# A change to a kernel

A Trainium2 kernel in Tile. Each change is traced through the code before it is run; then its result is given, and at the end why.

## The inputs

From the reference program:

~~~python
D_MODEL = 1024
BATCH = 1
SEQ = 1024
DEPTH = 2
N_MIXERS = 2
PLE_DIM = 256
CONV_DIM = D_MODEL
CONV_WIDTH = 31
HEAD_DIM = 64
HEADS_PER_GROUP = 8
DILATION_GROUPS = ((128, 1), (512, 4), (2048, 16))
N_GROUPS = len(DILATION_GROUPS)
QKV_DIM = N_GROUPS * HEADS_PER_GROUP * HEAD_DIM
ATTN_OUT_DIM = HEADS_PER_GROUP * HEAD_DIM
BLOCK = 128
ROPE_THETA = 500000.0
ROT_DIM = HEAD_DIM // 4
EPS = 1e-6
NEG_INF = -1e30
N_CONV_LAYERS = (DEPTH + 1) // 2
N_ATTN_LAYERS = DEPTH // 2
OUT_SCALE = (2.0 * DEPTH) ** -0.5
PLE_SCALE = 0.5
DEPTH_2 = 1
GRID_W = 64
NA_HEADS = 8
NA_HEAD_DIM = 64
NA_WIDTH = NA_HEADS * NA_HEAD_DIM
NA_ROWS = 8
NA_COLS = 16
RET_HEADS = 4
RET_QK_DIM = 64
RET_V_DIM = 2 * RET_QK_DIM
RET_QK_WIDTH = RET_HEADS * RET_QK_DIM
RET_V_WIDTH = RET_HEADS * RET_V_DIM
RET_CHUNK = 128
ROPE_BASE = 10000.0
MIX_WIDTH = NA_WIDTH + RET_V_WIDTH
IN_WIDTH = 3 * NA_WIDTH + 2 * RET_QK_WIDTH + 2 * RET_V_WIDTH
D_FF = 4 * D_MODEL
NEG = -1e30
F32 = jnp.float32
def setup_inputs(seed=0):
    out = dict(first_inputs(seed))
    for name, value in second_inputs(seed + 1).items():
        if name != "x":
            out[name + "_2"] = value
    return out
def setup_inputs(seed=0):
    import zlib
    import numpy as np
    out = dict(_drawn_inputs(seed))
    spreads = {}
    factors = {'norm_g': 8.0,
     'conv_dw_b': 6.37,
     'conv_ln_g': 8.0,
     'conv_ln_b': 8.0,
     'attn_q_norm': 8.0,
     'attn_k_norm': 8.0,
     'ple_norm_g': 64.0,
     'na_rpb_2': 200.0,
     'ret_norm_gain_2': 51.17,
     'norm_mix_2': 10.303,
     'norm_mlp_2': 51.744,
     'norm_final_2': 19.182}
    for name, (base, spread) in spreads.items():
        noise = np.random.default_rng([zlib.crc32(name.encode()), seed]).standard_normal(out[name].shape)
        drawn = base * np.exp(spread * noise) if base else spread * noise
        out[name] = __import__('jax').numpy.asarray(drawn.astype(out[name].dtype))
    for name, factor in factors.items():
        out[name] = (out[name] * factor).astype(out[name].dtype)
    return out
~~~

## The kernel

This version passes the check below. Parts that the changes do not touch are left out, as marked.

~~~python
import math
from contextlib import ExitStack
import numpy as np
import concourse.bass as bass
import concourse.tile as tile
from concourse import mybir
from concourse.masks import make_identity
F32 = mybir.dt.float32
FR = mybir.dt.float32r
BF = mybir.dt.bfloat16
I32 = mybir.dt.int32
AF = mybir.ActivationFunctionType
ALU = mybir.AluOpType
AX = mybir.AxisListType
PSUM = bass.MemoryType.PSUM
P = 128
S = 1024
D = 1024
KT = D // P
NT = S // P
EPS = 1e-6
NEG = -1e30
TAPS = 31
PAD = TAPS - 1
POOL_TAPS = 11
W_SIZE = 1024
W_PAIRS = 5
V_LG, V_LB, V_DB, N_VEC = range(4)
G_N0, G_P0, G_N1, G_P1, G_MIX, G_MLP, G_FIN = range(7)
class Kern:
    def __init__(self, tc, A):
        self.tc, self.nc, self.A = tc, tc.nc, A
        self.uid = 0
        self.dma_rr = 0
    def nm(self, s):
        self.uid += 1
        return f"{s}_{self.uid}"
    def pool(self, ctx, name, side=None, space=None, bufs=1):
        kw = dict(name=name, bufs=bufs, reuse_waits="tile")
        if side is not None:
            kw["side"] = side
        if space is not None:
            kw["space"] = space
        return ctx.enter_context(self.tc.tile_pool(**kw))
    def t(self, pool, shape, dt, tag, bufs=1):
        return pool.tile(shape, dt, tag=tag, name=self.nm(tag), bufs=bufs)
    def split(self, hi, lo, src, hi_eng="act", lo_eng="dve"):
        nc = self.nc
        if hi_eng == "act":
            nc.scalar.activation(hi, src, AF.Copy)
        elif hi_eng == "dve":
            nc.vector.tensor_copy(hi, src)
        else:
            nc.gpsimd.tensor_copy(hi, src)
        eng = nc.vector if lo_eng == "dve" else nc.gpsimd
        eng.tensor_tensor(out=lo, in0=src, in1=hi.bitcast(F32), op=ALU.subtract)
    def mm(self, *shape):
        return self.t(self.psm, list(shape) or [P, 512], F32, "mm", 2)
    def tr(self, *shape):
        return self.t(self.psm, list(shape) or [P, 4, P], F32, "tr", 2)
    def split_ps(self, hi, lo, src, scale=1.0):
        self.nc.scalar.activation(hi, src, AF.Copy, scale=scale)
        if scale == 1.0:
            self.nc.vector.tensor_tensor(out=lo, in0=src, in1=hi.bitcast(F32), op=ALU.subtract)
        else:
            self.nc.vector.scalar_tensor_tensor(out=lo, in0=src, scalar=scale, in1=hi.bitcast(F32),
                                                op0=ALU.mult, op1=ALU.subtract)
    def wpieces(self, src, kt, n, hi_eng="act", lo_eng="dve"):
        nc = self.nc
        per = W_SIZE // n
        got = []
        for k0 in range(0, kt, per):
            kk = min(per, kt - k0)
            st = self.t(self.wpool, [P, W_SIZE], F32, "ws", 2)
            nc.sync.dma_start(st[:, : kk * n], src[:, k0 * n : (k0 + kk) * n])
            pool, bufs = self.wpool, W_PAIRS
            if self.w_turn >= W_PAIRS:
                pool, bufs = self.wmore, self.n_more
            self.w_turn = (self.w_turn + 1) % (W_PAIRS + self.n_more)
            hi = self.t(pool, [P, W_SIZE], FR, "wh", bufs)
            lo = self.t(pool, [P, W_SIZE], FR, "wl", bufs)
            self.split(hi[:, : kk * n], lo[:, : kk * n], st[:, : kk * n], hi_eng, lo_eng)
            for k in range(kk):
                got.append((hi[:, k * n : (k + 1) * n], lo[:, k * n : (k + 1) * n]))
        return got
    def mm3(self, out, stat, mov, first, last):
        nc = self.nc
        (sh, sl), (mh, ml) = stat, mov
        nc.tensor.matmul(out, sh, mh, start=first, stop=False)
        nc.tensor.matmul(out, sh, ml, start=False, stop=False)
        nc.tensor.matmul(out, sl, mh, start=False, stop=last)
    def more_weights(self, ctx, n):
        self.n_more, self.w_turn = n, 0
        self.wmore = self.pool(ctx, self.nm("wmore"), side="left") if n else None
    def rstd(self, pool, ssq, n, width, tag="rstd"):
        nc = self.nc
        r = self.t(pool, [P, n], F32, tag, 4)
        nc.gpsimd.tensor_scalar(out=r, in0=ssq, scalar1=1.0 / width, scalar2=EPS, op0=ALU.mult, op1=ALU.add)
        nc.gpsimd.tensor_tensor(out=r, in0=r, in1=self.mhalf[:, :n], op=ALU.pow)
        return r
    def gain(self, pool, n, bufs=2):
        g = self.t(pool, [P, D], F32, "gain", bufs)
        self.nc.scalar.dma_start(g, self.A["gains"][n : n + 1, :].to_broadcast([P, D]))
        return g
    def normed(self, pool, x, gain, bufs=2):
        nc = self.nc
        junk = self.t(pool, [P, D], BF, "junk", 1)
        ssq = self.t(pool, [P, 1], F32, "ssq", 4)
        nc.scalar.activation(junk, x, AF.Square, accum_out=ssq)
        r = self.rstd(pool, ssq, 1, D, "rx")
        h = self.t(pool, [P, D], F32, "h", bufs)
        nc.vector.scalar_tensor_tensor(out=h, in0=x, scalar=r, in1=gain, op0=ALU.mult, op1=ALU.mult)
        return h
    def turn(self, h, hi, lo):
        nc = self.nc
        kt = h.shape[1] // P
        for k0 in range(0, kt, 4):
            kk = min(4, kt - k0)
            pt = self.tr()
            for k in range(kk):
                nc.tensor.transpose(pt[:, k, :], h[:, (k0 + k) * P : (k0 + k + 1) * P], self.ident)
            self.split_ps(hi(k0, kk), lo(k0, kk), pt[:, :kk, :])
    def full_dst(self, T, i):
        def g(k, kk):
            return T[:, k, i * P : (i + 1) * P] if kk == 1 else T[:, k : k + kk, i * P : (i + 1) * P]
        return g
    def tile_dst(self, T):
        def g(k, kk):
            return T[:, k, :] if kk == 1 else T[:, k : k + kk, :]
        return g
    def newH(self):
        return (self.t(self.hpool, [P, KT, S], FR, "Hh"), self.t(self.hpool, [P, KT, S], FR, "Hl"))
    def norm_into(self, pool, x, H, i, gain):
        h = self.normed(pool, x, gain)
        self.turn(h, self.full_dst(H[0], i), self.full_dst(H[1], i))
    def setup(self, ctx):
        nc, A = self.nc, self.A
        c = self.pool(ctx, "const", side="left")
        self.cpool = c
        self.ident = self.t(c, [P, P], F32, "ident")
        make_identity(nc, self.ident)
        self.vec = self.t(c, [P, N_VEC * 8], F32, "vec")
        nc.sync.dma_start(self.vec, A["vec"])
        self.wpool = self.pool(ctx, "w", side="left")
        self.hpool = self.pool(ctx, "H", side="right")
        self.psm = self.pool(ctx, "psm", space=PSUM)
        self.mhalf = self.t(c, [P, 16], F32, "mhalf")
        nc.gpsimd.memset(self.mhalf, -0.5)
def ple_proj(K, l, pp, pl):
    nc, A = K.nc, K.A
    w = [K.wpieces(A["ple_w_proj"][l, n], 2, 512) for n in range(2)]
    for i in range(NT):
        pi = K.t(pl, [P, 256], F32, "p", 2)
        nc.sync.dma_start(pi, A["p"][l, i * P : (i + 1) * P, :])
        ph = K.t(pl, [P, 2, P], FR, "ph", 2)
        pq = K.t(pl, [P, 2, P], FR, "pq", 2)
        K.turn(pi, K.tile_dst(ph), K.tile_dst(pq))
        for n in range(2):
            out = K.mm()
            for k in range(2):
                K.mm3(out, (ph[:, k, :], pq[:, k, :]), w[n][k], k == 0, k == 1)
            o = K.t(pl, [P, 512], F32, "sig", 3)
            nc.scalar.activation(o, out, AF.Copy)
            nc.sync.dma_start(pp[l][i * P : (i + 1) * P, n * 512 : (n + 1) * 512], o)
def layer0_segment(K, x_in, x1, x2, pp, zt, sg):
    with ExitStack() as ctx:
        K.more_weights(ctx, 3)
        pl = K.pool(ctx, "l0", side="right")
        ps = K.pool(ctx, "ps0", space=PSUM)
        conv_part(K, x_in, zt, sg, pp, pl, ps)
        return conv_out_part(K, x_in, zt, sg, pp, x1, x2, pl, ps)
def conv_part(K, x_in, zt, sg, pp, pl, ps):
    nc, A = K.nc, K.A
    H = K.newH()
    gn = K.gain(pl, G_N0)
    for i in range(NT):
        xi = K.t(pl, [P, D], F32, "x", 3)
        (nc.sync if i % 2 else nc.scalar).dma_start(xi, x_in[i * P : (i + 1) * P, :])
        K.norm_into(pl, xi, H, i, gn)
    dw = K.t(pl, [P, 8 * TAPS], F32, "dw")
    nc.scalar.dma_start(dw, A["dw"])
    def chan_gemm(w, n):
        out = K.mm()
        for k in range(KT):
            c = slice(n * 512, (n + 1) * 512)
            K.mm3(out, w[k], (H[0][:, k, c], H[1][:, k, c]), k == 0, k == KT - 1)
        return out
    ys = {}
    def ab(m):
        wb = K.wpieces(A["conv_w_in"][8 + m], KT, P)
        wa = K.wpieces(A["conv_w_in"][m], KT, P)
        y = K.t(pl, [P, PAD + S], F32, "y", 4)
        ys[m] = y
        nc.gpsimd.memset(y[:, :PAD], 0.0)
        for n in range(2):
            pb = chan_gemm(wb, n)
            sb = K.t(pl, [P, 512], F32, "sig", 3)
            nc.scalar.activation(sb, pb, AF.Sigmoid)
            pa = chan_gemm(wa, n)
            nc.vector.tensor_tensor(out=y[:, PAD + n * 512 : PAD + (n + 1) * 512], in0=pa, in1=sb, op=ALU.mult)
    def conv(m):
        y = ys.pop(m)
        acc = K.t(ps, [P, S], F32, "acc", 2)
        zp = K.t(pl, [P, S], F32, "pp", 2)
        nv = TAPS - POOL_TAPS
        for j in range(nv, TAPS):
            wj = dw[:, m * TAPS + j : m * TAPS + j + 1]
            if j == nv:
                nc.scalar.activation(zp, y[:, j : j + S], AF.Copy, scale=wj)
            else:
                tmp = K.t(pl, [P, S], F32, "x", 3)
                nc.scalar.activation(tmp, y[:, j : j + S], AF.Copy, scale=wj)
                nc.gpsimd.tensor_tensor(out=zp, in0=zp, in1=tmp, op=ALU.add)
        for j in range(nv):
            wj = dw[:, m * TAPS + j : m * TAPS + j + 1]
            if j == 0:
                nc.vector.tensor_scalar(out=acc, in0=y[:, j : j + S], scalar1=wj,
                                        scalar2=K.vec[:, V_DB * 8 + m : V_DB * 8 + m + 1],
                                        op0=ALU.mult, op1=ALU.add)
            else:
                nc.vector.scalar_tensor_tensor(out=acc, in0=y[:, j : j + S], scalar=wj, in1=acc,
                                               op0=ALU.mult, op1=ALU.add)
        nc.vector.tensor_tensor(out=zp, in0=acc, in1=zp, op=ALU.add)
        nc.sync.dma_start(zt[m], zp)
    def gate(m):
        w = K.wpieces(A["conv_w_in"][16 + m], KT, P)
        for n in range(2):
            pg = chan_gemm(w, n)
            g = K.t(pl, [P, 512], F32, "sig", 3)
            nc.scalar.activation(g, pg, AF.Silu)
            nc.sync.dma_start(sg[m][:, n * 512 : (n + 1) * 512], g)
    todo = [(ab, m) for m in range(8)] + [(gate, m) for m in range(8)] + [(lambda l: ple_proj(K, l, pp, pl), 0)]
    lead = {0: 3, 1: 4, 2: 5, 3: 7, 4: 9, 5: 11, 6: 13, 7: 16}
    n = 0
# ... lines 235 to 241 left out
class TokPhase:
    def __init__(self, K, w_src, kt, prep, done, pl, tags=("ah", "al")):
        self.K, self.w_src, self.kt, self.prep_f, self.done = K, w_src, kt, prep, done
        self.pl, self.tags = pl, tags
        self.act, self.w = {}, None
    def load(self):
        if self.w is None:
            self.w = [self.K.wpieces(self.w_src[n], self.kt, 512) for n in range(2)]
    def prep(self, i):
        K = self.K
        hi, lo = [K.t(self.pl, [P, self.kt, P], FR, t, 2 if self.tags[0] != self.tags[1] else 4) for t in self.tags]
        self.act[i] = (hi, lo, self.prep_f(i, hi, lo))
    def gemm(self, i):
        K = self.K
        self.load()
        hi, lo, more = self.act.pop(i)
        outs = []
        for n in range(2):
            out = K.mm()
            for k in range(self.kt):
                K.mm3(out, (hi[:, k, :], lo[:, k, :]), self.w[n][k], k == 0, k == self.kt - 1)
            outs.append(out)
        self.done(i, outs, more)
def run_tok(phases, ahead=2, fill=None):
    seq = [(p, i) for p in phases for i in range(NT)]
    for n in range(min(ahead, len(seq))):
        seq[n][0].prep(seq[n][1])
    if fill is not None:
        fill()
    for n, (p, i) in enumerate(seq):
        p.load()
        if n + ahead < len(seq):
            q, j = seq[n + ahead]
            q.prep(j)
        p.gemm(i)
def ple_phase(K, l, x1, x2, pp, gcol, pl, **kw):
    nc, A = K.nc, K.A
    gp, gn = K.gain(pl, G_P0 if l == 0 else G_P1), K.gain(pl, gcol)
    def prep(i, hi, lo):
        xi = K.t(pl, [P, D], F32, "x", 3)
        nc.sync.dma_start(xi, x1[i * P : (i + 1) * P, :])
        ppi = K.t(pl, [P, D], F32, "pp", 2)
        nc.sync.dma_start(ppi, pp[l][i * P : (i + 1) * P, :])
        h = K.normed(pl, xi, gp)
        K.turn(h, K.tile_dst(hi), K.tile_dst(lo))
        return xi, ppi
    def done(i, outs, more):
        xi, ppi = more
        for n, out in enumerate(outs):
            c = slice(n * 512, (n + 1) * 512)
            s = K.t(pl, [P, 512], F32, "sig", 3)
            nc.scalar.activation(s, out, AF.Sigmoid)
            nc.gpsimd.tensor_tensor(out=s, in0=s, in1=ppi[:, c], op=ALU.mult)
            nc.vector.tensor_tensor(out=xi[:, c], in0=xi[:, c], in1=s, op=ALU.add)
        nc.sync.dma_start(x2[i * P : (i + 1) * P, :], xi)
        if i == 0:
            ph.H = K.newH()
        K.norm_into(pl, xi, ph.H, i, gn)
    ph = TokPhase(K, A["ple_w_gate"][l], KT, prep, done, pl, **kw)
    return ph
def residual(K, i, outs, x_old, x_new, pl):
    nc = K.nc
    xi = K.t(pl, [P, D], F32, "x", 3)
    nc.sync.dma_start(xi, x_old[i * P : (i + 1) * P, :])
    for n, out in enumerate(outs):
        c = slice(n * 512, (n + 1) * 512)
        nc.vector.tensor_tensor(out=xi[:, c], in0=out, in1=xi[:, c], op=ALU.add)
    if x_new is not None:
        nc.sync.dma_start(x_new[i * P : (i + 1) * P, :], xi)
    return xi
def conv_out_part(K, x_in, zt, sg, pp, x1, x2, pl, ps):
    nc, A = K.nc, K.A
    def prep(i, hi, lo):
        z = K.t(pl, [P, KT, P], F32, "h", 2)
        g = K.t(pl, [P, KT, P], F32, "pp", 2)
        c = slice(i * P, (i + 1) * P)
        nc.sync.dma_start(z, zt.rearrange("m p t -> p m t")[:, :, c])
        nc.sync.dma_start(g, sg.rearrange("m p t -> p m t")[:, :, c])
        pt = K.t(ps, [P, KT, P], F32, "acc", 2)
        for m in range(KT):
            nc.tensor.transpose(pt[:, m, :], z[:, m, :], K.ident)
        st = K.t(pl, [P, 2, 6], F32, "st", 2)
        for n in range(2):
            nc.vector.bn_stats(st[:, n, :], pt[:, 4 * n : 4 * n + 4, :].rearrange("p a b -> p (a b)"))
        mv = K.t(pl, [P, 2], F32, "mv", 2)
        nc.vector.bn_aggr(mv, st.rearrange("p a b -> p (a b)"))
        r = K.rstd(pl, mv[:, 1:2], 1, 1.0, "rln")
        zn = K.t(pl, [P, KT, P], F32, "h", 2)
        nc.vector.tensor_scalar(out=zn, in0=pt, scalar1=mv[:, 0:1], scalar2=r,
                                op0=ALU.subtract, op1=ALU.mult)
        t = K.t(pl, [P, KT, P], F32, "x", 3)
        for k0 in range(0, KT, 4):
            pb = K.tr()
            for k in range(4):
                nc.tensor.transpose(pb[:, k, :], zn[:, k0 + k, :], K.ident)
            for k in range(4):
                m = k0 + k
                nc.scalar.activation(t[:, m, :], pb[:, k, :], AF.Silu,
                                     scale=K.vec[:, V_LG * 8 + m : V_LG * 8 + m + 1],
                                     bias=K.vec[:, V_LB * 8 + m : V_LB * 8 + m + 1])
        nc.vector.tensor_tensor(out=t, in0=t, in1=g, op=ALU.mult)
        K.split(hi, lo, t)
    def done(i, outs, more):
        residual(K, i, outs, x_in, x1, pl)
    def fill():
        ple_proj(K, 1, pp, pl)
    a = TokPhase(K, A["conv_w_out"], KT, prep, done, pl, tags=("y", "y"))
    b = ple_phase(K, 0, x1, x2, pp, G_N1, pl, tags=("y", "y"))
    run_tok([a, b], fill=fill)
    return b.H
DIL = (1, 4, 16)
ROT = 16
INV_FREQ = [float(v) for v in (np.float32(1.0) / np.power(np.float32(500000.0), np.arange(0, 16, 2, dtype=np.float32) / np.float32(16)))]
TWO_PI = 2.0 * math.pi
RND = 12582912.0
def two_pi_parts():
    a = np.float32(6.28125)
    b = np.float32(np.frombuffer((np.array([TWO_PI - float(a)], np.float32).view(np.uint32) & np.uint32(0xFFFFF000)).tobytes(), np.float32)[0])
    c = np.float32(TWO_PI - float(a) - float(b))
    return float(a), float(b), float(c)
def rope_tables(K, pl):
    nc, A = K.nc, K.A
    n = 24 * 8
    pi = K.t(pl, [P, 24], I32, "posi")
    nc.sync.dma_start(pi, A["pos"])
    pf = K.t(pl, [P, 24], F32, "posf")
    nc.vector.tensor_copy(pf, pi)
    ang = K.t(pl, [P, 8, 24], F32, "ang")
    for f in range(8):
        nc.vector.tensor_scalar(out=ang[:, f, :], in0=pf, scalar1=INV_FREQ[f], scalar2=None, op0=ALU.mult)
    trig = []
    pa, pb, pc = two_pi_parts()
    for which in range(2):
        shift = 0.25 if which == 0 else 0.0
        q = K.t(pl, [P, 8, 24], F32, "rq")
        r = K.t(pl, [P, 8, 24], F32, "trig", 2)
        nc.vector.tensor_scalar(out=q, in0=ang, scalar1=1.0 / TWO_PI, scalar2=shift, op0=ALU.mult, op1=ALU.add)
        nc.vector.tensor_scalar(out=q, in0=q, scalar1=RND, scalar2=None, op0=ALU.add)
        nc.vector.tensor_scalar(out=q, in0=q, scalar1=-RND, scalar2=None, op0=ALU.add)
        nc.vector.scalar_tensor_tensor(out=r, in0=q, scalar=-pa, in1=ang, op0=ALU.mult, op1=ALU.add)
        nc.vector.scalar_tensor_tensor(out=r, in0=q, scalar=-pb, in1=r, op0=ALU.mult, op1=ALU.add)
        nc.vector.scalar_tensor_tensor(out=r, in0=q, scalar=-pc, in1=r, op0=ALU.mult, op1=ALU.add)
        if which == 0:
            nc.vector.tensor_scalar(out=r, in0=r, scalar1=math.pi / 2, scalar2=None, op0=ALU.add)
        nc.vector.tensor_scalar(out=r, in0=r, scalar1=3.1415925, scalar2=-3.1415925, op0=ALU.min, op1=ALU.max)
        nc.scalar.activation(r, r, AF.Sin)
        trig.append(r)
    cos, sin = trig
    gn = K.t(pl, [P, 2, 64], F32, "qkg")
    nc.sync.dma_start(gn, A["qk_gain"])
    TC = K.t(pl, [P, 24, 2, 16], F32, "TC")
    TS = K.t(pl, [P, 24, 2, 16], F32, "TS")
    bc = lambda ap: ap.unsqueeze(1).to_broadcast([P, 24, 8])
    for w in range(2):
        c3 = cos.rearrange("p f n -> p n f")
        s3 = sin.rearrange("p f n -> p n f")
        nc.vector.tensor_tensor(out=TC[:, :, w, 0:8], in0=c3, in1=bc(gn[:, w, 0:8]), op=ALU.mult)
        nc.vector.tensor_tensor(out=TC[:, :, w, 8:16], in0=c3, in1=bc(gn[:, w, 8:16]), op=ALU.mult)
        nc.vector.tensor_tensor(out=TS[:, :, w, 8:16], in0=s3, in1=bc(gn[:, w, 0:8]), op=ALU.mult)
        nc.vector.scalar_tensor_tensor(out=TS[:, :, w, 0:8], in0=s3, scalar=-1.0, in1=bc(gn[:, w, 8:16]),
                                       op0=ALU.mult, op1=ALU.mult)
    return gn, TC, TS
def attn_segment(K, H, y_dram):
    nc, tc, A = K.nc, K.tc, K.A
    passes = [(0, 0), (2, 0), (1, 0), (1, 1), (2, 1), (0, 1)]
    last = {0: 1, 1: 0}
    gdram = {p: tc.dram_tile([S, 264], F32, name=f"go{p[0]}{p[1]}") for p in passes if last[p[1]] != p[0]}
    with ExitStack() as ctx:
        K.more_weights(ctx, 3)
        pl = K.pool(ctx, "attn", side="right")
        ps = K.pool(ctx, "ps2", space=PSUM)
        mask01 = K.t(pl, [P, 384], F32, "mask01")
        nc.sync.dma_start(mask01, A["mask01"])
        mask2 = K.t(pl, [P, P], F32, "mask2")
        nc.sync.dma_start(mask2, A["mask2"])
        masks = [mask01, mask01, mask2]
        gn, TC, TS = rope_tables(K, pl)
        KRh = K.t(pl, [P, 2, 4, P], FR, "KRh")
        KRl = K.t(pl, [P, 2, 4, P], FR, "KRl")
        def tokens(g, s):
            if g == 2:
                return slice(s, S, 8)
            if g == 1:
                return slice(s // 2 + 512 * (s % 2), 512 * (s % 2 + 1), 4)
            return slice(s * P, (s + 1) * P)
        def stat(g, s):
            return lambda k: (H[0][:, k, tokens(g, s)], H[1][:, k, tokens(g, s)])
        def stage_a(c, g, hh, s, w):
            st = stat(g, s)
            slot = c["n"] % 4
            qk = K.mm()
            for k in range(KT):
                K.mm3(qk, st(k), w[0][k], k == 0, k == KT - 1)
            vv = K.mm(P, 4, 64)
            for k in range(KT):
                K.mm3(vv, st(k), w[1][k], k == 0, k == KT - 1)
            sq = K.t(pl, [P, 512], F32, "sq", 2)
            nc.scalar.activation(sq, qk, AF.Square)
            ssq = K.t(pl, [P, 8], F32, "ssq8", 3)
            nc.vector.tensor_reduce(out=ssq, in_=sq.rearrange("p (h d) -> p h d", h=8), op=ALU.add, axis=AX.X)
            r = K.rstd(pl, ssq, 8, 64, "r8")
            qn = K.t(pl, [P, 2, 4, 64], F32, "qn", 2)
            nc.vector.tensor_tensor(out=qn.rearrange("p g h d -> p (g h) d"), in0=qk.rearrange("p (h d) -> p h d", h=8),
                                    in1=r.unsqueeze(2).to_broadcast([P, 8, 64]), op=ALU.mult)
            V = K.t(pl, [P, 4, P], FR, "V", 4)
            nc.scalar.activation(V[:, :, 0:64], vv, AF.Copy)
            nc.vector.tensor_tensor(out=V[:, :, 64:128], in0=vv, in1=V[:, :, 0:64].bitcast(F32), op=ALU.subtract)
            i = g * 8 + s
            tb = lambda T, a, b: T[:, i, :, a:b].unsqueeze(2).to_broadcast([P, 2, 4, b - a])
            t2 = K.t(pl, [P, 2, 4, 16], F32, "rot", 2)
            nc.gpsimd.tensor_tensor(out=t2[:, :, :, 0:8], in0=qn[:, :, :, 8:16], in1=tb(TS, 0, 8), op=ALU.mult)
            nc.gpsimd.tensor_tensor(out=t2[:, :, :, 8:16], in0=qn[:, :, :, 0:8], in1=tb(TS, 8, 16), op=ALU.mult)
            nc.gpsimd.tensor_tensor(out=qn[:, :, :, 0:16], in0=qn[:, :, :, 0:16], in1=tb(TC, 0, 16), op=ALU.mult)
            nc.gpsimd.tensor_tensor(out=qn[:, :, :, 0:16], in0=qn[:, :, :, 0:16], in1=t2, op=ALU.add)
            nc.gpsimd.tensor_tensor(out=qn[:, :, :, 16:64], in0=qn[:, :, :, 16:64],
                                    in1=gn[:, :, 16:64].unsqueeze(2).to_broadcast([P, 2, 4, 48]), op=ALU.mult)
            pt = K.tr()
            qf = qn.rearrange("p g h d -> p (g h d)")
            for j in range(4):
                nc.tensor.transpose(pt[:, j, :], qf[:, j * P : (j + 1) * P], K.ident)
# ... lines 462 to 466 left out
        def stage_b(c, g, hh, s, cur, prev):
            slot = cur["slot"]
            if prev is None:
                nb, vs = 1, [cur["V"]]
                mk = masks[g][:, 128:256] if g < 2 else masks[g]
                kk = lambda T, a, pr: T[64 * a : 64 * a + 64, pr, slot, :]
            elif slot > 0:
                nb, vs = 2, [prev["V"], cur["V"]]
                mk = masks[g][:, 0:256]
                kk = lambda T, a, pr: T[64 * a : 64 * a + 64, pr, slot - 1 : slot + 1, :]
            else:
                nb, vs = 2, [cur["V"], prev["V"]]
                mk = masks[g][:, 128:384]
                kk = lambda T, a, pr: T[64 * a : 64 * a + 64, pr, 0:4:3, :]
            nk = nb * P
            if g == last[hh]:
                G = K.t(pl, [P, 3, 264], F32, "G0", 2)
                for n, o in enumerate(o for o in range(3) if o != g):
                    nc.sync.dma_start(G[:, 1 + n, :], gdram[o, hh][tokens(g, s), :])
                go = G[:, 0, :]
            else:
                go = K.t(pl, [P, 264], F32, "G", 2)
            o_ps = K.t(ps, [P, 4, P], F32, "o", 1)
            for pr in range(2):
                pe = K.t(pl, [P, 2, 256], F32, "pe", 3)
                sps = [K.t(ps, [P, 256], F32, "s", 2) for _ in range(2)]
                for a in range(2):
                    qh, ql = cur["Q"][0][64 * a : 64 * a + 64, pr, :], cur["Q"][1][64 * a : 64 * a + 64, pr, :]
                    K.mm3(sps[a][:, :nk], (qh, ql), (kk(KRh, a, pr), kk(KRl, a, pr)), True, True)
                for a in range(2):
                    h = 2 * pr + a
                    nc.vector.tensor_tensor_reduce(out=pe[:, a, :nk], in0=sps[a][:, :nk], in1=mk, scale=-0.125, scalar=3e38,
                                                   op0=ALU.add, op1=ALU.min, accum_out=go[:, 256 + h : 257 + h])
                    nc.scalar.activation(pe[:, a, :nk], pe[:, a, :nk], AF.Exp, scale=-1.0,
                                         bias=go[:, 256 + h : 257 + h], accum_out=go[:, 260 + h : 261 + h])
                pt = K.t(ps, [P, 2, 2, P], F32, "pt", 1)
                for a in range(2):
                    for b in range(nb):
                        nc.tensor.transpose(pt[:, a, b, :], pe[:, a, b * P : (b + 1) * P], K.ident)
                Th = K.t(pl, [P, 2, 2, P], FR, "Th", 2)
                Tl = K.t(pl, [P, 2, 2, P], FR, "Tl", 2)
                K.split_ps(Th[:, :, :nb, :], Tl[:, :, :nb, :], pt[:, :, :nb, :])
                for a in range(2):
                    h = 2 * pr + a
                    for b in range(nb):
                        nc.tensor.matmul(o_ps[:, h, :], Th[:, a, b, :], vs[b][:, h, :], start=b == 0, stop=False)
                        nc.tensor.matmul(o_ps[:, h, 0:64], Tl[:, a, b, :], vs[b][:, h, 0:64], start=False, stop=b == nb - 1)
            tmp = K.t(pl, [P, 4, 64], F32, "otmp", 2)
            nc.scalar.activation(tmp, o_ps[:, :, 64:128], AF.Copy)
            nc.vector.tensor_tensor(out=go[:, 0:256].rearrange("p (h d) -> p h d", h=4), in0=o_ps[:, :, 0:64], in1=tmp, op=ALU.add)
            if g == last[hh]:
                combine(g, hh, s, G)
            else:
                nc.sync.dma_start(gdram[g, hh][tokens(g, s), :], go)
        def combine(g, hh, s, G):
# ... lines 522 to 538 left out
            nc.vector.tensor_tensor(out=y, in0=y, in1=G[:, 2, 0:256], op=ALU.add)
            nc.sync.dma_start(y_dram[tokens(g, s), hh * 256 : (hh + 1) * 256], y)
        c = {"n": 0}
        steps = [(g, hh, s) for g, hh in passes for s in range(NT)]
        ws = {}
        def weights(g, hh):
            if (g, hh) not in ws:
                ws.clear()
                a = A["attn_w_qkv"][g * 2 + hh]
                ws[(g, hh)] = K.wpieces(a[:, : KT * 512], KT, 512), K.wpieces(a[:, KT * 512 :], KT, 256)
            return ws[(g, hh)]
        def run_a(n):
            g, hh, s = steps[n]
            r = stage_a(c, g, hh, s, weights(g, hh))
            c["n"] += 1
            return r
        done = {0: run_a(0)}
        for n, (g, hh, s) in enumerate(steps):
            if n + 1 < len(steps):
                done[n + 1] = run_a(n + 1)
            has_prev = (g == 0 and s > 0) or (g == 1 and s % 2 == 1)
            stage_b(c, g, hh, s, done[n], done[n - 1] if has_prev else None)
            done.pop(n - 1, None)
def attn_out_segment(K, H, y_dram, pp, x2, x3, x4):
    nc, A = K.nc, K.A
    with ExitStack() as ctx:
        K.more_weights(ctx, 3)
        pl = K.pool(ctx, "tok1", side="right")
        wg = K.wpieces(A["attn_w_gate"], KT, 512)
        def prep(i, hi, lo):
            y = K.t(pl, [P, 512], F32, "h", 2)
            t = slice(i * P, (i + 1) * P)
            nc.sync.dma_start(y, y_dram[t, :])
            out = K.mm()
            for k in range(KT):
                K.mm3(out, (H[0][:, k, t], H[1][:, k, t]), wg[k], k == 0, k == KT - 1)
            g = K.t(pl, [P, 512], F32, "sig", 3)
            nc.scalar.activation(g, out, AF.Silu)
            nc.vector.tensor_tensor(out=y, in0=y, in1=g, op=ALU.mult)
            K.turn(y, K.tile_dst(hi), K.tile_dst(lo))
        def done(i, outs, more):
            residual(K, i, outs, x2, x3, pl)
        a = TokPhase(K, A["attn_w_out"], 4, prep, done, pl)
        b = ple_phase(K, 1, x3, x4, pp, G_MIX, pl)
        run_tok([a, b])
        return b.H
NA_BAND = (0, 8, 24, 32)
def decay_tables(K, pl):
    nc, A = K.nc, K.A
    z = K.t(pl, [P, 8], F32, "z")
    nc.sync.dma_start(z, A["decay"])
    cv = K.t(pl, [P, 4], F32, "cvec")
    nc.sync.dma_start(cv, A["ret_idx"])
    diff = K.t(pl, [P, 2, P], F32, "raw", 2)
    nc.sync.dma_start(diff, A["ret_diff"])
    e = K.t(pl, [P, 8], F32, "dec_e")
# ... lines 595 to 618 left out
    DT = K.t(pl, [P, 4, P], F32, "DT")
# ... lines 620 to 624 left out
    nc.vector.tensor_scalar(out=DT, in0=DT, scalar1=0.125, scalar2=None, op0=ALU.mult)
    xi = K.t(pl, [P, 4, 2], F32, "xi")
    ze = K.t(pl, [P, 4, 2], F32, "ze")
    cd = K.t(pl, [P, 4], F32, "cd")
    for d in range(2):
        l = lg[:, 4 * d : 4 * d + 4]
        nc.vector.tensor_scalar(out=xi[:, :, d], in0=l, scalar1=cv[:, d : d + 1], scalar2=None, op0=ALU.mult)
        nc.vector.tensor_scalar(out=ze[:, :, d], in0=l, scalar1=cv[:, 2 + d : 3 + d], scalar2=None, op0=ALU.mult)
        nc.vector.tensor_scalar(out=cd[64 * d : 64 * d + 64, :], in0=lg[64 * d : 64 * d + 64, 4 * d : 4 * d + 4],
                                scalar1=128.0, scalar2=None, op0=ALU.mult)
    nc.scalar.activation(xi, xi, AF.Exp)
    nc.scalar.activation(ze, ze, AF.Exp)
    nc.vector.tensor_scalar(out=ze, in0=ze, scalar1=0.125, scalar2=None, op0=ALU.mult)
    nc.scalar.activation(cd, cd, AF.Exp)
    return DT, xi, ze, cd
def mix_segment(K, H, mix, sgd):
    nc, tc, A = K.nc, K.tc, K.A
    nvd = tc.dram_tile([S, 8, P], FR, name="nvd")
    nqd = tc.dram_tile([4, 2, 2, P, S], FR, name="nqd")
    with ExitStack() as ctx:
        K.more_weights(ctx, 0)
        ev = K.pool(ctx, "ev", side="left")
        ps = K.pool(ctx, "ps4", space=PSUM)
        w = {}
        def tok_gemm(name, i):
            if name not in w:
                w[name] = K.wpieces(A[name], KT, 512)
            out = K.mm()
            t = slice(i * P, (i + 1) * P)
            for k in range(KT):
                K.mm3(out, (H[0][:, k, t], H[1][:, k, t]), w[name][k], k == 0, k == KT - 1)
            return out
        def nv(i):
            out = tok_gemm("w_in2_nv", i).rearrange("p (h d) -> p h d", h=8)
            v = K.t(ev, [P, 8, 2, 64], FR, "ev", 2)
            K.split_ps(v[:, :, 0, :], v[:, :, 1, :], out)
            nc.gpsimd.dma_start(nvd[i * P : (i + 1) * P], v.rearrange("p h x d -> p h (x d)"))
        def nqk(pr, which, n):
# ... lines 663 to 670 left out
            if which == 0:
                v = lambda x: e[:, x, :].rearrange("p (b r c) -> p b r c", b=4, r=8)
                K.split_ps(v(0), v(1), out.rearrange("p (r b c) -> p b r c", r=8, b=4))
            else:
                K.split_ps(e[:, 0, :], e[:, 1, :], out, 0.125)
            nc.gpsimd.dma_start(nqd[pr, which].rearrange("x p t -> p x t")[:, :, c], e)
        def rgate(half, i):
            name = f"rg{half}"
            if name not in w:
                w[name] = K.wpieces(A["w_in2_rg"][half], KT, 256)
            out = K.mm(P, 256)
            t, c = slice(i * P, (i + 1) * P), slice(half * 256, (half + 1) * 256)
            for k in range(KT):
                K.mm3(out, (H[0][:, k, t], H[1][:, k, t]), w[name][k], k == 0, k == KT - 1)
            g = K.t(ev, [P, 256], F32, "ev", 2)
            nc.scalar.activation(g, out, AF.Copy)
            nc.sync.dma_start(sgd[t, c], g)
# ... lines 688 to 690 left out
        def fill(n):
            for _ in range(min(n, len(todo))):
                f, a = todo.pop(0)
                f(*a)
# ... lines 695 to 705 left out
    nc, tc, A = K.nc, K.tc, K.A
    DT, xi, ze, cd = decay_tables(K, pl)
# ... lines 708 to 758 left out
    def zeros():
        z = K.t(pl, [P, 4, P], F32, "raw", 2)
        nc.gpsimd.memset(z, 0.0)
        return z
# ... lines 763 to 784 left out
        sh = K.t(pl, [P, 4, P], FR, "rsh", 2)
# ... lines 786 to 814 left out
def neighbourhood(K, mix, nvd, nqd, plan, pl, ps):
    nc, tc, A = K.nc, K.tc, K.A
    mixv = mix.rearrange("(r c) f -> r c f", c=64)
    vv = nvd.rearrange("(b r c) h e -> r c b (h e)", b=4, r=4)
    def load(pr):
# ... lines 820 to 825 left out
        VB = K.t(pl, [P, 4, 4, 2 * P], FR, "VB", 2)
# ... lines 827 to 882 left out
def mix_out_segment(K, mix, sgd, x4, x5):
    nc, A = K.nc, K.A
    with ExitStack() as ctx:
        K.more_weights(ctx, 3)
        pl = K.pool(ctx, "tok2", side="right")
        gm = K.gain(pl, G_MLP, 1)
        rgain = K.t(pl, [P, 512], F32, "rgain")
        nc.sync.dma_start(rgain, A["ret_gain"])
        H = K.newH()
        def prep(i, hi, lo):
            y = K.t(pl, [P, D], F32, "y", 2)
            nc.sync.dma_start(y, mix[i * P : (i + 1) * P, :])
            g = K.t(pl, [P, 512], F32, "gs", 2)
            nc.sync.dma_start(g, sgd[i * P : (i + 1) * P, :])
            nc.gpsimd.tensor_tensor(out=y[:, 512:1024], in0=y[:, 512:1024], in1=rgain, op=ALU.mult)
            nc.scalar.activation(g, g, AF.Silu)
            nc.vector.tensor_tensor(out=y[:, 512:1024], in0=y[:, 512:1024], in1=g, op=ALU.mult)
            K.turn(y, K.tile_dst(hi), K.tile_dst(lo))
        def done(i, outs, more):
            xi = residual(K, i, outs, x4, x5, pl)
            K.norm_into(pl, xi, H, i, gm)
        run_tok([TokPhase(K, A["w_out2"], KT, prep, done, pl)])
    return H
def mlp_segment(K, x5, H, out):
    nc, tc, A = K.nc, K.tc, K.A
    with ExitStack() as ctx:
        K.more_weights(ctx, 1)
        pl = K.pool(ctx, "mlp", side="right")
        ps = K.pool(ctx, "ps6", space=PSUM)
        xs = []
        for i in range(NT):
            xi = K.t(pl, [P, D], F32, "xres", NT)
            nc.sync.dma_start(xi, x5[i * P : (i + 1) * P, :])
            xs.append(xi)
        gf = K.gain(pl, G_FIN, 1)
        NF = 4096 // P
        def up(f):
# ... lines 920 to 932 left out
        def down(us, f0):
            ws = [K.wpieces(A["w_down"][f0 + j], 1, D)[0] for j in range(len(us))]
            for i in range(NT):
                for n in range(2):
                    c = slice(n * 512, (n + 1) * 512)
                    o = K.t(ps, [P, 512], F32, "acc", 4)
                    for j, (uh, ul) in enumerate(us):
                        t = slice(i * P, (i + 1) * P)
                        K.mm3(o, (uh[:, t], ul[:, t]), (ws[j][0][:, c], ws[j][1][:, c]), j == 0, j == len(us) - 1)
                    nc.vector.tensor_tensor(out=xs[i][:, c], in0=o, in1=xs[i][:, c], op=ALU.add)
        us = [up(0), up(1)]
        for f in range(0, NF, 2):
            nxt = [up(f + 2), up(f + 3)] if f + 2 < NF else None
            down(us, f)
            us = nxt
        for i in range(NT):
            junk = K.t(pl, [P, D], BF, "junk", 1)
            ssq = K.t(pl, [P, 1], F32, "ssq", 4)
            nc.scalar.activation(junk, xs[i], AF.Square, accum_out=ssq)
            r = K.rstd(pl, ssq, 1, D, "rx")
            nc.vector.scalar_tensor_tensor(out=xs[i], in0=xs[i], scalar=r, in1=gf, op0=ALU.mult, op1=ALU.mult)
            nc.sync.dma_start(out[i * P : (i + 1) * P, :], xs[i])
def dump(K, src, out):
    with ExitStack() as c2:
        pl = K.pool(c2, "dump", side="right")
        for i in range(NT):
            o = K.t(pl, [P, D], F32, "o", 2)
            K.nc.sync.dma_start(o[:, :src.shape[1]], src[i * P : (i + 1) * P, :])
            K.nc.sync.dma_start(out[i * P : (i + 1) * P, :src.shape[1]], o[:, :src.shape[1]])
def first_norm(K, x, gcol):
    H = K.newH()
    with ExitStack() as c:
        pl = K.pool(c, "norm", side="right")
        gcol = K.gain(pl, gcol)
        for i in range(NT):
            xi = K.t(pl, [P, D], F32, "x", 2)
            K.nc.scalar.dma_start(xi, x[i * P : (i + 1) * P, :])
            K.norm_into(pl, xi, H, i, gcol)
    return H
def program(tc, A, out, upto=99, start=0):
    K = Kern(tc, A)
    def dram(name, shape):
        return tc.dram_tile(shape, F32, name=name)
    with ExitStack() as ctx:
        K.setup(ctx)
        x0 = A["x"]
        pp = [dram(f"pp{l}", [S, D]) for l in range(2)]
        x1, x2, x3, x4 = [dram(f"x{j}", [S, D]) for j in range(1, 5)]
        y = dram("y", [S, 512])
        if start == 0:
            zt, sg = dram("zt", [KT, P, S]), dram("sg", [KT, P, S])
            H1 = layer0_segment(K, x0, x1, x2, pp, zt, sg)
            if upto == 0:
                return dump(K, x2, out)
        if start == 1:
            H1 = first_norm(K, x0, G_N1)
        if start <= 1:
            attn_segment(K, H1, y)
            if upto == 1:
                return dump(K, y, out)
            H2 = attn_out_segment(K, H1, y, pp, x2, x3, x4)
        if start == 2:
            H2 = first_norm(K, x0, G_MIX)
            x4 = x0
        mix, sgd = dram("mix", [S, D]), dram("sgd", [S, 512])
        if start <= 2:
            mix_segment(K, H2, mix, sgd)
            if upto == 2:
                return dump(K, mix, out)
            x5 = dram("x5", [S, D])
            H3 = mix_out_segment(K, mix, sgd, x4, x5)
        else:
            H3 = first_norm(K, x0, G_MLP)
            x5 = x0
        mlp_segment(K, x5, H3, out)
def chunked(w, n):
    k, m = w.shape
    return np.ascontiguousarray(
        w.reshape(k // P, P, m // n, n).transpose(2, 1, 0, 3).reshape(m // n, P, (k // P) * n))
def cols(v):
    return np.asarray(v).reshape(8, P).T
def token_order(g, s):
    p = np.arange(P)
    if g == 0:
        return P * s + p
    if g == 1:
        return s // 2 + 4 * (P * (s % 2) + p)
    return s + 8 * p
def host(inp):
# ... lines 1022 to 1039 left out
    a["attn_w_gate"] = chunked(w[:, 4608:], 512)[0]
    a["attn_w_out"] = chunked(inp["attn_w_out"][0], 512)
    a["qk_gain"] = np.ascontiguousarray(np.broadcast_to(
        np.stack([inp["attn_q_norm"][0], inp["attn_k_norm"][0]])[None], (P, 2, 64)))
# ... lines 1044 to 1067 left out
    inv = (1.0 / (10000.0 ** (np.arange(0, 64, 2, dtype=np.float32) / np.float32(64)))).astype(np.float32)
    ang = np.arange(S, dtype=np.float32)[:, None] * inv[None]
    trig = np.stack([np.cos(ang), np.sin(ang)]).astype(np.float32)
    a["ret_trig"] = np.ascontiguousarray(trig.reshape(2, NT, P, 32).transpose(2, 0, 1, 3))
    rpb = np.pad(inp["na_rpb_2"][0], ((0, 0), (0, 1), (0, 1)), constant_values=NEG)
    qr, qc = np.arange(P) // 16, np.arange(P) % 16
    kr, kc = np.arange(384) // 32, np.arange(384) % 32
    tiles = []
# ... lines 1076 to 1087 left out
def kernel(**inputs):
    import concourse.bacc as bacc
    from concourse.bass_utils import run_bass_kernel_spmd
    arrays = {"in_" + k: v for k, v in host(inputs).items()}
    nc = bacc.Bacc("TRN2", target_bir_lowering=False, num_devices=1)
    A = {n[3:]: nc.dram_tensor(n, a.shape, mybir.dt.from_np(a.dtype), kind="ExternalInput").ap()
         for n, a in arrays.items()}
    out = nc.dram_tensor("out", (S, D), F32, kind="ExternalOutput").ap()
    with tile.TileContext(nc, schedule_with_timeline_sim=True) as tc:
        program(tc, A, out)
    r = run_bass_kernel_spmd(nc, [arrays], core_ids=[0])
    return r.results[0]["out"].reshape(1, S, D)
~~~

## The check

Each version is built for the chip and then run in the instruction-level simulator with its race detector on. The run must end, and the outputs must be finite and agree with the reference within bounds. A version can fail by a data race, a semaphore race, a deadlock, NaN or inf, wrong values, a read of memory that it has not written, or a refusal by the build. The simulator fills memory that was never written with NaN and refuses most reads of bytes that still belong to an earlier tile. Tile gives a tile its slot at its first write; tiles of one tag take their slots in the order in which the code first writes them, while other ready work may be reordered; a deadlock over slots is found when the kernel is built.

## Change 1, to the kernel above

~~~diff
--- before.py
+++ after.py
@@ -102,9 +102,9 @@
         g = self.t(pool, [P, D], F32, "gain", bufs)
         self.nc.scalar.dma_start(g, self.A["gains"][n : n + 1, :].to_broadcast([P, D]))
         return g
-    def normed(self, pool, x, gain, bufs=2):
+    def normed(self, pool, x, gain, junk=None, bufs=2):
         nc = self.nc
-        junk = self.t(pool, [P, D], BF, "junk", 1)
+        junk = self.t(*(junk or (pool, [P, D], BF, "junk", 1)))
         ssq = self.t(pool, [P, 1], F32, "ssq", 4)
         nc.scalar.activation(junk, x, AF.Square, accum_out=ssq)
         r = self.rstd(pool, ssq, 1, D, "rx")
@@ -130,8 +130,8 @@
         return g
     def newH(self):
         return (self.t(self.hpool, [P, KT, S], FR, "Hh"), self.t(self.hpool, [P, KT, S], FR, "Hl"))
-    def norm_into(self, pool, x, H, i, gain):
-        h = self.normed(pool, x, gain)
+    def norm_into(self, pool, x, H, i, gain, junk=None):
+        h = self.normed(pool, x, gain, junk)
         self.turn(h, self.full_dst(H[0], i), self.full_dst(H[1], i))
     def setup(self, ctx):
         nc, A = self.nc, self.A
@@ -274,34 +274,35 @@
             q, j = seq[n + ahead]
             q.prep(j)
         p.gemm(i)
-def ple_phase(K, l, x1, x2, pp, gcol, pl, **kw):
+def ple_phase(K, l, x1, x2, pp, gcol, pl, sh=None, **kw):
     nc, A = K.nc, K.A
     gp, gn = K.gain(pl, G_P0 if l == 0 else G_P1), K.gain(pl, gcol)
+    junk = (sh, [P, D], BF, "h", 2) if sh else None
     def prep(i, hi, lo):
         xi = K.t(pl, [P, D], F32, "x", 3)
         nc.sync.dma_start(xi, x1[i * P : (i + 1) * P, :])
-        ppi = K.t(pl, [P, D], F32, "pp", 2)
+        ppi = K.t(sh, [P, D], F32, "x", 2) if sh else K.t(pl, [P, D], F32, "pp", 2)
         nc.sync.dma_start(ppi, pp[l][i * P : (i + 1) * P, :])
-        h = K.normed(pl, xi, gp)
+        h = K.normed(pl, xi, gp, junk)
         K.turn(h, K.tile_dst(hi), K.tile_dst(lo))
         return xi, ppi
     def done(i, outs, more):
         xi, ppi = more
         for n, out in enumerate(outs):
             c = slice(n * 512, (n + 1) * 512)
-            s = K.t(pl, [P, 512], F32, "sig", 3)
+            s = K.t(sh or pl, [P, 512], F32, "sig", 3)
             nc.scalar.activation(s, out, AF.Sigmoid)
             nc.gpsimd.tensor_tensor(out=s, in0=s, in1=ppi[:, c], op=ALU.mult)
             nc.vector.tensor_tensor(out=xi[:, c], in0=xi[:, c], in1=s, op=ALU.add)
         nc.sync.dma_start(x2[i * P : (i + 1) * P, :], xi)
         if i == 0:
             ph.H = K.newH()
-        K.norm_into(pl, xi, ph.H, i, gn)
+        K.norm_into(pl, xi, ph.H, i, gn, junk)
     ph = TokPhase(K, A["ple_w_gate"][l], KT, prep, done, pl, **kw)
     return ph
-def residual(K, i, outs, x_old, x_new, pl):
+def residual(K, i, outs, x_old, x_new, pl, bufs=3):
     nc = K.nc
-    xi = K.t(pl, [P, D], F32, "x", 3)
+    xi = K.t(pl, [P, D], F32, "x", bufs)
     nc.sync.dma_start(xi, x_old[i * P : (i + 1) * P, :])
     for n, out in enumerate(outs):
         c = slice(n * 512, (n + 1) * 512)
@@ -359,21 +360,21 @@
     b = np.float32(np.frombuffer((np.array([TWO_PI - float(a)], np.float32).view(np.uint32) & np.uint32(0xFFFFF000)).tobytes(), np.float32)[0])
     c = np.float32(TWO_PI - float(a) - float(b))
     return float(a), float(b), float(c)
-def rope_tables(K, pl):
+def rope_tables(K, pl, sh):
     nc, A = K.nc, K.A
     n = 24 * 8
     pi = K.t(pl, [P, 24], I32, "posi")
     nc.sync.dma_start(pi, A["pos"])
     pf = K.t(pl, [P, 24], F32, "posf")
     nc.vector.tensor_copy(pf, pi)
-    ang = K.t(pl, [P, 8, 24], F32, "ang")
+    ang = K.t(sh, [P, 8, 24], F32, "sig", 3)
     for f in range(8):
         nc.vector.tensor_scalar(out=ang[:, f, :], in0=pf, scalar1=INV_FREQ[f], scalar2=None, op0=ALU.mult)
     trig = []
     pa, pb, pc = two_pi_parts()
     for which in range(2):
         shift = 0.25 if which == 0 else 0.0
-        q = K.t(pl, [P, 8, 24], F32, "rq")
+        q = K.t(sh, [P, 8, 24], F32, "h", 2)
         r = K.t(pl, [P, 8, 24], F32, "trig", 2)
         nc.vector.tensor_scalar(out=q, in0=ang, scalar1=1.0 / TWO_PI, scalar2=shift, op0=ALU.mult, op1=ALU.add)
         nc.vector.tensor_scalar(out=q, in0=q, scalar1=RND, scalar2=None, op0=ALU.add)
@@ -401,7 +402,7 @@
         nc.vector.scalar_tensor_tensor(out=TS[:, :, w, 0:8], in0=s3, scalar=-1.0, in1=bc(gn[:, w, 8:16]),
                                        op0=ALU.mult, op1=ALU.mult)
     return gn, TC, TS
-def attn_segment(K, H, y_dram):
+def attn_segment(K, H, y_dram, sh):
     nc, tc, A = K.nc, K.tc, K.A
     passes = [(0, 0), (2, 0), (1, 0), (1, 1), (2, 1), (0, 1)]
     last = {0: 1, 1: 0}
@@ -415,7 +416,7 @@
         mask2 = K.t(pl, [P, P], F32, "mask2")
         nc.sync.dma_start(mask2, A["mask2"])
         masks = [mask01, mask01, mask2]
-        gn, TC, TS = rope_tables(K, pl)
+        gn, TC, TS = rope_tables(K, pl, sh)
         KRh = K.t(pl, [P, 2, 4, P], FR, "KRh")
         KRl = K.t(pl, [P, 2, 4, P], FR, "KRl")
         def tokens(g, s):
@@ -435,12 +436,12 @@
             vv = K.mm(P, 4, 64)
             for k in range(KT):
                 K.mm3(vv, st(k), w[1][k], k == 0, k == KT - 1)
-            sq = K.t(pl, [P, 512], F32, "sq", 2)
+            sq = K.t(sh, [P, 512], F32, "sig", 3)
             nc.scalar.activation(sq, qk, AF.Square)
             ssq = K.t(pl, [P, 8], F32, "ssq8", 3)
             nc.vector.tensor_reduce(out=ssq, in_=sq.rearrange("p (h d) -> p h d", h=8), op=ALU.add, axis=AX.X)
             r = K.rstd(pl, ssq, 8, 64, "r8")
-            qn = K.t(pl, [P, 2, 4, 64], F32, "qn", 2)
+            qn = K.t(sh, [P, 2, 4, 64], F32, "h", 2)
             nc.vector.tensor_tensor(out=qn.rearrange("p g h d -> p (g h) d"), in0=qk.rearrange("p (h d) -> p h d", h=8),
                                     in1=r.unsqueeze(2).to_broadcast([P, 8, 64]), op=ALU.mult)
             V = K.t(pl, [P, 4, P], FR, "V", 4)
@@ -480,7 +481,7 @@
                 kk = lambda T, a, pr: T[64 * a : 64 * a + 64, pr, 0:4:3, :]
             nk = nb * P
             if g == last[hh]:
-                G = K.t(pl, [P, 3, 264], F32, "G0", 2)
+                G = K.t(sh, [P, D], F32, "x", 2)[:, : 3 * 264].rearrange("p (n d) -> p n d", n=3)
                 for n, o in enumerate(o for o in range(3) if o != g):
                     nc.sync.dma_start(G[:, 1 + n, :], gdram[o, hh][tokens(g, s), :])
                 go = G[:, 0, :]
@@ -503,8 +504,8 @@
                 for a in range(2):
                     for b in range(nb):
                         nc.tensor.transpose(pt[:, a, b, :], pe[:, a, b * P : (b + 1) * P], K.ident)
-                Th = K.t(pl, [P, 2, 2, P], FR, "Th", 2)
-                Tl = K.t(pl, [P, 2, 2, P], FR, "Tl", 2)
+                Th = K.t(sh, [P, 2, 2, P], FR, "ah", 2)
+                Tl = K.t(sh, [P, 2, 2, P], FR, "al", 2)
                 K.split_ps(Th[:, :, :nb, :], Tl[:, :, :nb, :], pt[:, :, :nb, :])
                 for a in range(2):
                     h = 2 * pr + a
@@ -559,27 +560,27 @@
             has_prev = (g == 0 and s > 0) or (g == 1 and s % 2 == 1)
             stage_b(c, g, hh, s, done[n], done[n - 1] if has_prev else None)
             done.pop(n - 1, None)
-def attn_out_segment(K, H, y_dram, pp, x2, x3, x4):
+def attn_out_segment(K, H, y_dram, pp, x2, x3, x4, sh):
     nc, A = K.nc, K.A
     with ExitStack() as ctx:
         K.more_weights(ctx, 3)
         pl = K.pool(ctx, "tok1", side="right")
         wg = K.wpieces(A["attn_w_gate"], KT, 512)
         def prep(i, hi, lo):
-            y = K.t(pl, [P, 512], F32, "h", 2)
+            y = K.t(sh, [P, 512], F32, "h", 2)
             t = slice(i * P, (i + 1) * P)
             nc.sync.dma_start(y, y_dram[t, :])
             out = K.mm()
             for k in range(KT):
                 K.mm3(out, (H[0][:, k, t], H[1][:, k, t]), wg[k], k == 0, k == KT - 1)
-            g = K.t(pl, [P, 512], F32, "sig", 3)
+            g = K.t(sh, [P, 512], F32, "sig", 3)
             nc.scalar.activation(g, out, AF.Silu)
             nc.vector.tensor_tensor(out=y, in0=y, in1=g, op=ALU.mult)
             K.turn(y, K.tile_dst(hi), K.tile_dst(lo))
         def done(i, outs, more):
-            residual(K, i, outs, x2, x3, pl)
-        a = TokPhase(K, A["attn_w_out"], 4, prep, done, pl)
-        b = ple_phase(K, 1, x3, x4, pp, G_MIX, pl)
+            residual(K, i, outs, x2, x3, sh, 2)
+        a = TokPhase(K, A["attn_w_out"], 4, prep, done, sh)
+        b = ple_phase(K, 1, x3, x4, pp, G_MIX, pl, sh)
         run_tok([a, b])
         return b.H
 NA_BAND = (0, 8, 24, 32)
@@ -987,10 +988,12 @@
         if start == 1:
             H1 = first_norm(K, x0, G_N1)
         if start <= 1:
-            attn_segment(K, H1, y)
-            if upto == 1:
-                return dump(K, y, out)
-            H2 = attn_out_segment(K, H1, y, pp, x2, x3, x4)
+            with ExitStack() as c2:
+                sh = K.pool(c2, "both", side="right")
+                attn_segment(K, H1, y, sh)
+                if upto == 1:
+                    return dump(K, y, out)
+                H2 = attn_out_segment(K, H1, y, pp, x2, x3, x4, sh)
         if start == 2:
             H2 = first_norm(K, x0, G_MIX)
             x4 = x0
~~~

### Trace

1. The hunks, in order.
- `normed` and `norm_into` take an optional `junk` tuple for the scratch tile.
- `ple_phase` takes `sh`. With it, `junk` is `(sh, "h", 2)`, `ppi` moves from `pl` "pp" to `sh` "x" with 2 slots, and `s` moves to `sh` "sig" with 3.
- `residual` takes `bufs`.
- `rope_tables`: `ang` goes to `sh` "sig" (3), `q` to `sh` "h" (2).
- `stage_a`: `sq` goes to `sh` "sig", `qn` to `sh` "h".
- `stage_b`: `G` becomes a view of a `[P, D]` tile in `sh` "x" (2), and `Th`, `Tl` go to `sh` "ah", "al" (2).
- `attn_out_segment`: `y` goes to `sh` "h", `g` to `sh` "sig", the residual `xi` to `sh` "x" (2), and phase `a` takes `hi`, `lo` from `sh` "ah", "al". Phase `b` keeps `pl` for `hi`, `lo`, `xi`, `h` and the gains.
- `program` opens pool "both" around the two segments. PSUM tiles are untouched.

2. Do the signatures still bind? `normed(pl, xi, gp, junk)` fills the new fourth parameter, and no printed caller passes `bufs` by position. Layer 0 calls `ple_phase(K, 0, x1, x2, pp, G_N1, pl, tags=("y", "y"))`, so `sh` and `junk` are None and its tiles are as before. The tests `if sh` and `sh or pl` need a true pool object; the Trainium skill does not say how a pool evaluates. Slot counts agree per tag: "h" 2, "x" 2, "sig" 3, "ah" and "al" 2 (`TokPhase.prep` gives 2 when the tags differ).

3. Space per partition. `sh` holds "sig" 3 × 2 KiB = 6, "h" 2 × 2 KiB = 4 (`junk` is 1024 bf16 = 2 KiB), "x" 2 × 4 KiB = 8, "ah" and "al" 2 × 2 KiB each = 8, total 26 KiB. Pool "attn" loses "sq" 4096, "qn" 4096, "G0" 6336, "Th" and "Tl" 8192, "ang" and "rq" 1536, which is 24256 bytes against 26624 added: growth of 2368 bytes. Pool "tok1" loses "pp" 8, "junk" 2 and "sig" 6 KiB, so that segment grows by 10 KiB. Its total: `w` 8 + 40, `wmore` 24, `H` 64, `sh` 26, "tok1" with "h" 8, "x" 12, "ah"/"al" 16, "gain" 16 = 52. The sum is 214 KiB plus constants near 1 KiB.

4. Does 215 KiB fit? The Trainium skill, page "SBUF — State Buffer", gives 224 KiB active and about 208 KiB usable once the descriptor scratch is reserved. The passing version of this segment sums to 48 + 24 + 64 + 68 = 204 KiB plus constants, under 208. The 68 is "h" 8, "sig" 6, "x" 12, "ah"/"al" 16, "gain" 16, "pp" 8, "junk" 2. The new version comes to 49152 + 24576 + 65536 + 26624 + 53248 = 219136 bytes before small tiles, above 212992 (208 KiB) and below 229376 (224 KiB). The passing layer 0 tests the limit: 48 + 24 + 64, then "gain" 8, "x" 12, "junk" 2, "h" 8, "dw" 1, "y" 4 × 4216 bytes = 16.5, "sig" 6, "pp" 8, "p" 2, "ph"/"pq" 4, about 204 KiB. That also stays under 208, so nothing shows that more is allowed.

5. Recheck of the "gain" count in step 3. `gain(self, pool, n, bufs=2)` makes `[P, D]` fp32 tiles of 4 KiB with 2 slots, which is 8 KiB, not 16. "tok1" is then 44 KiB new and 60 KiB old. The new total is 219136 − 8192 = 210944 bytes. Small tiles: `ident` 512, `vec` 128, `mhalf` 64, "ssq" and "rx" 8 slots of 32 = 256, together 960. The sum is 211904, which is about 900 bytes below about 212,800. It fits narrowly. The attention total depends on lines left out.

6. Slots in `rope_tables` and `stage_a`. `ang` takes one "sig" slot, and its last readers are the `r` lines, which need nothing from `stage_a`. The two `q` tiles fill both "h" slots and are released by vector work alone. Each `qn` is read by the transposes of its own `stage_a`. Lines 462 to 466 and most of `combine` are left out. No cycle shows in the printed lines.

7. `G` uses columns 0 to 791 of 1024. Rows 1 and 2 come by DMA, and row 0 is written through `go`: 0:256, 256:260, 260:264. The bytes read are those read before. `Th`, `Tl` have the same dtype as phase `a`'s `[P, 4, P]` FR tiles and the same size, 2 KiB.

8. Tag `sh` "x" in `attn_out_segment`, 2 slots. `run_tok` has `seq` = a0..a7, b0..b7 and `ahead=2`. Trip n runs `q.prep(j)` for `seq[n+2]` before `p.gemm(i)`. Writers of the tag in code order:
- n = 0..5: residual `xi` r0..r5, each released after its `dma_start(x_new...)`.
- n = 6: `b.prep(0)` writes `ppi0`, then `a.gemm(6)` writes r6.
- n = 7: `b.prep(1)` writes `ppi1`, then `a.gemm(7)` writes r7.
- n = 8: `b.prep(2)` writes `ppi2`, then `b.gemm(0)` runs `done(0)`, the reader of `ppi0`.
`ppi0` takes slot A, r6 takes B and frees it, `ppi1` takes B. r7 needs a slot, so `ppi0` or `ppi1` must be released first, by `in1=ppi[:, c]` in b's `done`. Can b's `done(0)` run ahead of r7?

9. What `b.gemm(0)` needs. Its `hi`, `lo` come from `b.prep(0)`, which reads `x3` rows 0 to 127, stored by r0: free of r7. Its weights are four pieces for each of two halves, 8 pairs, and the ring holds `W_PAIRS` 5 + 3 = 8. These need every weight of `a` released, which needs the matmuls of `a.gemm(7)` only. Those can run if they have PSUM slots.

10. PSUM tag "mm" has 2 slots: `self.t(self.psm, ..., "mm", 2)`. `a.gemm(7)` writes two `out` tiles, holding both. Their only reader is `tensor_tensor(out=xi[:, c], in0=out, in1=xi[:, c])` in `residual`, which needs r7 loaded. The `out` tiles of `b.gemm(0)` follow in the same tag's write order, so they wait for a release. The cycle closes: r7 waits for an "x" slot, held by `ppi0` and `ppi1`; their readers wait for the sigmoid of `b.gemm` outputs; those wait for an "mm" slot; both slots wait for r7. Before the change `ppi` sat alone in "pp", and "x" had 3 slots for b's `xi0`, `xi1` and r7, so r7 had room.

11. Remaining places. `sh` "h" holds `y` and `junk` tiles, each with short lives: `junk` has no reader, and `y7` is finished by its own `turn`. "sig" tiles `g` and `s` are consumed within their own `prep` or `done`. `pl` "x" now holds only b's `xi`, three live at most with 3 slots.

12. Weighing. The slot cycle of steps 8 to 10 follows from the fixed write order of tags "x" and "mm", so it holds on every schedule and should be found at build. A space refusal is only possible: about 1 KiB is spare in the output segment, and the attention segment grows by 2368 bytes on a total that cannot be formed. The forecast is a deadlock over slots at r7.

Verdict before the run: it deadlocks (chance of passing: 3 in 100).

### Result

The version deadlocked.

~~~text
DeadlockException: Deadlock detected!
Tile x_2411_12545 (needed by I-12546, InstDMACopy from kernel.py::283) is waiting for a slot of tag 'x' of pool 'tok1' (bufs=3); all of that tag's slots are held by x_2339_12268, x_2352_12327, x_2389_12434.
Tile ah_2387_12432 (needed by I-12451, InstActivation from kernel.py::62) is waiting for a slot of tag 'ah' of pool 'tok1' (bufs=2); all of that tag's slots are held by ah_2337_12266, ah_2350_12325.
Tile x_2362_12379 (needed by I-12380, InstDMACopy from kernel.py::306) is waiting for a slot of tag 'x' of pool 'both' (bufs=2); all of that tag's slots are held by x_2340_12270, x_2353_12329.
Tile mm_2397_12460 (needed by I-12461, InstMatmult from kernel.py::89) is waiting for a slot of tag 'mm' of pool 'psm' (bufs=2); all of that tag's slots are held by mm_2360_12353, mm_2361_12366.
Tile ws_2551_13353 (needed by I-13354, InstDMACopy from kernel.py::75) is waiting for a slot of tag 'ws' of pool 'w' (bufs=2); all of that tag's slots are held by ws_2545_13341, ws_2548_13347.
Tile wh_2546_13343 (needed by I-13345, InstActivation from kernel.py::50) is waiting for a slot of tag 'wh' of pool 'w' (bufs=5); all of that tag's slots are held by wh_2364_12386, wh_2367_12392, wh_2370_12398, wh_2373_12404, wh_2376_12410.
If the tiles on a line above must be live at the same time, raise bufs= for their tag or give some of them another tag.
  line 1099, in kernel: with tile.TileContext(nc, schedule_with_timeline_sim=True) as tc:
~~~

## Trying a fix

Steps 8 to 10 found it. `x_2362` is r7, refused by tag 'x' of 'both', where `x_2340` and `x_2353` are `ppi0` and `ppi1`; `mm_2360` and `mm_2361` await r7, blocking `mm_2397` of `b.gemm(0)`. Residual tiles need slots apart from `ppi`; 'x' of 'tok1' has three.

~~~diff
--- before.py
+++ after.py
@@ -579,5 +579,5 @@
             K.turn(y, K.tile_dst(hi), K.tile_dst(lo))
         def done(i, outs, more):
-            residual(K, i, outs, x2, x3, sh, 2)
+            residual(K, i, outs, x2, x3, pl)
         a = TokPhase(K, A["attn_w_out"], 4, prep, done, sh)
         b = ple_phase(K, 1, x3, x4, pp, G_MIX, pl, sh)
~~~

Tag 'x' of "tok1" now holds b's `xi0`, `xi1` and r7 in three slots, as in the passing kernel; storing r7 frees one for `xi2`. `ppi` is alone in its two slots once attention ends. No tile size or slot count changes, so the output segment keeps about 1 KiB spare by the trace's count. The main risks are a space limit or an attention fault resting on left-out lines; the message names no attention tile. Chance of passing: 88 in 100.

The patched version passed the check.

The run confirms that moving the residual tile closes the deadlock, that the pools fit, and that no second fault was hidden behind it; the patched version was not run on a chip. The patch cures the fault and gives up one part of the change: phase `a`'s residual tile leaves the shared pool. The attention tiles, `y`, `g`, `ppi` and `junk` stay there, and `residual` keeps a `bufs` parameter that no printed caller sets.

## Why change 1 failed

The deciding rule comes from the check's description and the code: tiles of one tag are first written in code order, and a slot frees only after its tile's last use. Before the change, the prefetched `ppi` tiles had tag "pp" to themselves, and three "x" slots left one for the last residual load, so its slot never depended on a later phase's matmul.

On a chip. The build stops while the instructions are being ordered, so no program exists and nothing reaches a chip.

The trace in hindsight. The forecast was right. Steps 8 and 10 decided it.

False: step 3, "gain" 16 and "214 KiB", truly 8 and 206. Step 4, "204 KiB" for the old segment and "219136 bytes", truly 196 and 210944; step 5 repaired the gain count. The same slip made "52" in step 3 and "68" in step 4 (truly 44 and 60), and step 4's "above 212992" is false, since 210944 is below it. Step 5, "`vec` 128": `N_VEC` is 3, so 96 bytes, sum 211872, about 950 spare.

Steps 6 and 7 rested partly on left-out lines of `stage_a` and `combine`.

Settled: `if sh` is true, since the `ppi` tiles hold slots in "both". The patched version keeps the same tags, tile sizes and slot counts and passed, so the space fits.

To carry over. When a change merges tiles of two phases into one tag or lowers its `bufs` under a loop that prefetches ahead, list the tag's writes in code order at the phase boundary. Check that each tile waiting for a slot is not itself needed, through another tag such as the PSUM outputs, to release the holders.
